# A change to a kernel

A Trainium2 kernel in raw Bass. Each change is traced through the code before it is run; then its result is given, and at the end why.

## The inputs

From the reference program:

~~~python
D_MODEL = 1024
BATCH = 1
SEQ = 512
DEPTH = 1
D_RNN = 1536
LRU_HEADS = 16
LRU_HEAD_DIM = D_RNN // LRU_HEADS
CONV_WIDTH = 4
LRU_C = 8.0
D_S5 = D_MODEL
S5_GROUP = 16
S5_GROUPS = D_S5 // S5_GROUP
S5_STATE = 64
S5_CHUNK = 128
SPLITS = (D_RNN, 2 * D_RNN, 2 * D_RNN + D_S5, 2 * D_RNN + D_S5 + D_MODEL)
D_IN = 2 * D_RNN + D_S5 + 2 * D_MODEL
N_EXPERTS = 64
TOP_K = 8
N_EXPERT_GROUPS = 8
TOPK_GROUPS = 4
D_EXPERT = 256
ROUTED_SCALE = 2.5
EXPERT_CHUNK = 8
D_PLE = 256
LN_EPS = 1e-5
ALPHA = (2 * DEPTH) ** 0.25
BETA = (8 * DEPTH) ** -0.25
kernel_name = 'hybrid_rglru_s5_moe_deepnorm'
~~~

The reference program's inputs, by name, type and shape:

~~~text
x: float32 [1, 512, 1024]
p: float32 [1, 1, 512, 256]
w_in: float32 [1, 1024, 6144]
conv_w: float32 [1, 4, 1536]
conv_b: float32 [1, 1536]
lru_wa: float32 [1, 16, 96, 96]
lru_ba: float32 [1, 16, 96]
lru_wx: float32 [1, 16, 96, 96]
lru_bx: float32 [1, 16, 96]
lru_lambda: float32 [1, 1536]
w_lru_out: float32 [1, 1536, 1024]
s5_a_re: float32 [1, 64, 64]
s5_a_im: float32 [1, 64, 64]
s5_b_re: float32 [1, 64, 64, 16]
s5_b_im: float32 [1, 64, 64, 16]
s5_c_re: float32 [1, 64, 16, 64]
s5_c_im: float32 [1, 64, 16, 64]
s5_d: float32 [1, 1024]
s5_log_dt: float32 [1, 64]
w_glu: float32 [1, 1024, 2048]
b_glu: float32 [1, 2048]
w_out: float32 [1, 1024, 1024]
ln1_g: float32 [1, 1024]
ln1_b: float32 [1, 1024]
router_w: float32 [1, 1024, 64]
router_bias: float32 [1, 64]
moe_w_gate: float32 [1, 64, 1024, 256]
moe_w_up: float32 [1, 64, 1024, 256]
moe_w_down: float32 [1, 64, 256, 1024]
shared_w_gate: float32 [1, 1024, 256]
shared_w_up: float32 [1, 1024, 256]
shared_w_down: float32 [1, 256, 1024]
ple_w: float32 [1, 256, 1024]
ple_gate_w: float32 [1, 1024, 1024]
ple_gate_b: float32 [1, 1024]
ln2_g: float32 [1, 1024]
ln2_b: float32 [1, 1024]
~~~

## The kernel

This version passes the check below. Parts that the changes do not touch are left out, as marked.

~~~python
import concourse.bass as bass
from concourse import mybir
from contextlib import ExitStack
import math
P = 128
T = 512
TT = T // P
D = 1024
KD = D // P
D_RNN = 1536
MR = D_RNN // P
NB = 4
ML = MR // NB
# ... lines 14 to 17 left out
NS = 64
L = 8
NC = T // L
NQ = G // 2
QB = NQ // NB
GB = G // NB
# ... lines 24 to 33 left out
OV = (T * K - E) // SL
NT = E + OV
LEVELS = (T - 1) // SL
NOROW = 2 * T
# ... lines 38 to 45 left out
INPUTS = ["x", "p", "w_in", "conv_w", "conv_b", "lru_wa", "lru_ba", "lru_wx", "lru_bx", "lru_lambda",
          "w_lru_out", "s5_a_re", "s5_a_im", "s5_b_re", "s5_b_im", "s5_c_re", "s5_c_im", "s5_d",
          "s5_log_dt", "w_glu", "b_glu", "w_out", "ln1_g", "ln1_b", "router_w", "router_bias",
          "moe_w_gate", "moe_w_up", "moe_w_down", "shared_w_gate", "shared_w_up", "shared_w_down",
          "ple_w", "ple_gate_w", "ple_gate_b", "ln2_g", "ln2_b"]
def decoder_layer(nc, A, out):
# ... lines 52 to 59 left out
    with ctx:
# ... lines 61 to 63 left out
        banks = [ctx.enter_context(nc.psum_tensor(f"bank{i}", [P, 512], f32)) for i in range(8)]
        def dram(name, shape, dt=f32):
            return nc.dram_tensor(name, shape, dt, kind="Internal").ap()
        u_dram = dram("u_dram", (T, D))
        k_dram = dram("k_dram", (NB, GB, GP, (2 * L - 1) * GP))
        x1_dram = dram("x1_dram", (T, D))
        acc_dram = dram("acc_dram", (T, D))
# ... lines 71 to 73 left out
        def at(off, cols, rows_=P):
            assert off + cols <= COLS, (off, cols)
            return arena[0:rows_, off:off + cols]
# ... lines 77 to 80 left out
        def part(name, off, n, width):
            assert off % 8 == 0 and off + n * width <= COLS
            t = nc.alloc_sbuf_tensor_at(name, (P, n * width), f32r, offset=arena_at + 4 * off)
            return t[:, :].rearrange("p (k t) -> p k t", k=n)
        def plain(name, off, n, width):
            assert off % 8 == 0 and off + n * width <= COLS
            t = nc.alloc_sbuf_tensor_at(name, (P, n * width), f32, offset=arena_at + 4 * off)
            return t[:, :].rearrange("p (k t) -> p k t", k=n)
        def tile_parts(name, offs):
            return [part(f"{name}{k}", o, 1, T)[:, 0] for k, o in enumerate(offs)]
# ... lines 91 to 93 left out
        chan = new(112)
        c_lru = new(2 * MR)
        lnt = new(8 * MR)
        eps_t = new(8)
        x_off = top[0]
        xT = new(KD * T).rearrange("p (k t) -> p k t", k=KD)
        late = top[0]
        xH = tile_parts("x_high", [late + k * T for k in range(KD)])
        xL = tile_parts("x_low", [x_off + k * T for k in range(KD)])
        new(KD * T)
        ylru_off = top[0]
        ylru = new(MR * T).rearrange("p (m t) -> p m t", m=MR)
        ys_off = top[0]
        ysT = new(KD * T).rearrange("p (m t) -> p m t", m=KD)
        mid = top[0]
        wa_at = [mid + m * 2 * KD * P for m in range(ML)]
        new(ML * 2 * KD * P)
        wa = [at(o, KD * P).rearrange("p (k c) -> p k c", k=KD) for o in wa_at]
        wa_lo = [part(f"wa_low{n}", o, KD, P) for n, o in enumerate(wa_at)]
        wa_hi = [part(f"wa_high{n}", o + KD * P, KD, P) for n, o in enumerate(wa_at)]
        bd = new(2 * ML * CB).rearrange("p (g k c) -> p g k c", g=2, k=ML)
        lru_off = top[0]
        xc = new(ML * T).rearrange("p (m t) -> p m t", m=ML)
        rr = new(ML * T).rearrange("p (m t) -> p m t", m=ML)
        ii = new(ML * T).rearrange("p (m t) -> p m t", m=ML)
        aa = new(ML * T).rearrange("p (m t) -> p m t", m=ML)
        s5_off = top[0]
# ... lines 121 to 141 left out
        V = new(4 * NQ).rearrange("p (c b q) -> p c b q", c=4, b=NB)
        new(2 * QB * NC + 4 * QB - 4 * NQ)
        Et = at(ys_off, NB * 2 * QB * NC).rearrange("p (b c q n) -> p b c q n", b=NB, c=2, q=QB)
# ... lines 145 to 153 left out
        te4 = [at(ylru_off + (ML + 2 * n) * T, NQ * NC // 2).rearrange("p (b q n) -> p b q n", b=NB, q=QB) for n in range(4)]
        wu = at(ylru_off, KD * D).rearrange("p (k c) -> p k c", k=KD)
        xtok0 = at(r_off, TT * D).rearrange("p (t d) -> p t d", t=TT)
        usb = at(rt_off, TT * D).rearrange("p (t d) -> p t d", t=TT)
# ... lines 158 to 163 left out
        pr = at(qc_off, (L + 1) * 2 * P, NQ).rearrange("p (j c x) -> p j c x", j=L + 1, c=2)
        sm = at(tmp_off + 256, 12 * P, NQ).rearrange("p (v x) -> p v x", v=12)
        ldt = at(tmp_off + 256 + 12 * P, 4, NQ)
        pq0, pq1 = (at(o, 4 * P, NQ).rearrange("q (j x) -> q j x", j=4) for o in (hp_off, hp_off + 512))
        PB = 2 * MR * P
        WB = 4 * KD * 2 * P + MR * 2 * P
# ... lines 170 to 178 stand in the diff
        wb_lo = [part(f"wb_low{n}", o, MR, P) for n, o in enumerate(wb_at)]
        wb_hi = [part(f"wb_high{n}", o + MR * P, MR, P) for n, o in enumerate(wb_at)]
        lH_off = mid + 2 * PB
        lH = tile_parts("lru_high", [lH_off + k * T for k in range(MR)])
        lL = tile_parts("lru_low", [ylru_off + k * T for k in range(MR)])
        yH = tile_parts("s5_high", [s5_off + k * T for k in range(KD - 1)] + [lH_off + MR * T])
        yL = tile_parts("s5_low", [ys_off + k * T for k in range(KD)])
# ... lines 186 to 192 stand in the diff
        tmpd = [at(b1 + 10240, D), at(tail + 4096, D)]
        acc = at(m_off, TT * D).rearrange("p (t d) -> p t d", t=TT)
        lnp = at(sg_off, 5 * D).rearrange("p (v d) -> p v d", v=5)
        wrt = at(tail + 5120, KD * E).rearrange("p (k e) -> p k e", k=KD)
        gu_at = (b1, tail, late + 4096, b0)
        gu_raw = [plain(f"gate_up{n}", o, 2 * KD, F) for n, o in enumerate(gu_at)]
# ... lines 199 to 201 left out
        dn = [plain(f"down{n}", o, 2, D) for n, o in enumerate(dn_at)]
        dn_row = [v.rearrange("p k c -> p (k c)") for v in dn]
        xg = [at(late + n * D, D, SL) for n in range(4)]
        xg_all = at(late, 4 * D, SL)
        xgT = at(tail + 4096, KD * SL).rearrange("p (k s) -> p k s", k=KD)
        xe_hi = part("rows_high", tail + 4096, KD, SL)
        xe_lo = part("rows_low", tail + 4096 + KD * SL, KD, SL)
        gu_hi = [part(f"gate_up_high{n}", o, 2, w)[:, :, 0:KD * F].rearrange("p w (k f) -> p w k f", k=KD)
                 for n, (o, w) in enumerate(((x_off, KD * F), (b1 + 8192, sg_off - b1 - 8192)))]
        gu_lo = [part(f"gate_up_low{n}", o, 2 * KD, F) for n, o in enumerate(gu_at)]
        heT = [at(b1 + 10240 + 512 * n, SL) for n in range(2)]
        heT_hi = [part(f"hidden_high{n}", b1 + 10336 + 512 * n, 1, SL)[:, 0] for n in range(2)]
        heT_lo = [part(f"hidden_low{n}", b1 + 10432 + 512 * n, 1, SL)[:, 0] for n in range(2)]
        dn_hi = [part(f"down_high{n}", o, 1, D)[:, 0] for n, o in enumerate((sg_off + 4 * D, m_off))]
        dn_lo = [part(f"down_low{n}", o, 1, D)[:, 0] for n, o in enumerate(dn_at)]
        hid_e = [at(tail + 5632 + n * F, F, SL) for n in range(2)]
        ohT = at(b1 + 10240, F).rearrange("p (k s) -> p k s", k=2)
        yb = [at(late + 8192 + n * D, D, SL) for n in range(2)]
# ... lines 220 to 253 left out
        eqp = at(x_off, TT * K * E).rearrange("p (t k e) -> p t k e", t=TT, k=K)
        pair = at(x_off + 2048, TT * EG * EG).rearrange("p (t a b) -> p t a b", t=TT, a=EG)
        pair2 = at(x_off + 2304, TT * EG * EG).rearrange("p (t a b) -> p t a b", t=TT, a=EG)
        in_tile = [at(x_off + t * K * NT, K * NT).rearrange("p (k n) -> p k n", k=K) for t in range(TT)]
        at_slot = [at(o, 2 * K * SL).rearrange("p (v k s) -> p v k s", v=2, k=K)
                   for o in (late, late + 2 * K * SL, sg_off, b0 + 6144)]
        s_x = [sem(f"x_tile_loaded{t}") for t in range(TT)]
        names = """ple_val wu2_loaded scaled last_ready rows_added col_seen sc_col  acc_stored slot_col  U2_turned b_val  rows_loaded s5_loaded bc_loaded wu_loaded const_ready xT_put xT_act xT_dve rows_put rows_kept
            bc_put bc_kept u_put u_kept u_stored dar_ready polar_ready
            powers_ready powers_put powers_kept lru_c_ready
            high_ready low_ready w_high w_split K_kept u2_loaded bd_loaded bd_zeroed U_put U_kept xproj_put conv_begun conv_done
# ... lines 265 to 271 stand in the diff
            sh_put sh_silu sh_hid sh_hT_put sh_hT sh_y_put sh_done texp_ready
            xT_e_put xT_e_high xT_e_low g_e_put silu_e hid_e hT_e_put hT_e_kept y_e_put y_e_act y_e_dve
             hT_e_high dn_e_high dn_e_low
             gu_e_high gu_e_low
             o_w         o_y_kept o_put o_act o_dve
            over_done out_ready out_stored""".split()
        S = {n: sem(n) for n in names}
        s_w = [sem(f"weights_loaded{n}") for n in range(4)]
# ... lines 280 to 293 left out
        w_in, w_glu, w_lo, w_out = A["w_in"][0], A["w_glu"][0], A["w_lru_out"][0], A["w_out"][0]
        x_tok = A["x"][0].rearrange("(t p) d -> p t d", p=P)
# ... lines 296 to 298 left out
        X_COL, G_COL, U_COL, GA_COL, GB_COL = 0, D_RNN, 2 * D_RNN, 2 * D_RNN + D, 2 * D_RNN + 2 * D
# ... lines 300 to 311 left out
        def _(sp):
            for t in range(TT):
                sp.dma_start(xtok0[:, t, :], x_tok[:, t, :]).then_inc(s_x[t], 16)
            srcs = [(A["conv_w"][0].rearrange("w (m p) -> (w m) p", p=P), 4 * MR)]
            srcs += [(A[n][0].rearrange("(m p) -> m p", p=P), MR) for n in ("conv_b",)]
            srcs += [(A[n][0].rearrange("h j -> (h j)").rearrange("(m p) -> m p", p=P), MR) for n in ("lru_ba", "lru_bx")]
            srcs += [(A["lru_lambda"][0].rearrange("(m p) -> m p", p=P), MR)]
            srcs += [(A["b_glu"][0].rearrange("(m p) -> m p", p=P), 2 * KD)]
# ... lines 320 to 323 left out
            sp.dma_start(drow, A["s5_d"][0].rearrange("(g j) -> g j", j=GP)).then_inc(S["rows_loaded"], 16)
            sp.dma_start(p_are, A["s5_a_re"][0].rearrange("(q h) n -> q (h n)", h=2)).then_inc(S["s5_loaded"], 16)
            sp.dma_start(p_aim, A["s5_a_im"][0].rearrange("(q h) n -> q (h n)", h=2)).then_inc(S["s5_loaded"], 16)
            sp.dma_start(ldt[:, 0:2], A["s5_log_dt"][0].rearrange("(q h) -> q h", h=2)).then_inc(S["s5_loaded"], 16)
            sp.dma_start(wu[:, :, 0:512], w_in_k[:, :, U_COL:U_COL + 512]).then_inc(S["wu_loaded"], 16)
            for c, n in enumerate(("s5_b_re", "s5_b_im")):
                sp.dma_start(braw[:, c].rearrange("p x j -> p (x j)"),
                             A[n][0].rearrange("(q h) n j -> q (h n j)", h=2)).then_inc(S["bc_loaded"], 16)
            for c, n in enumerate(("s5_c_re", "s5_c_im")):
                for h in range(2):
                    sp.dma_start(craw[c][:, :, h * NS:(h + 1) * NS],
                                 A[n][0].rearrange("(q h) j n -> h q j n", h=2)[h]).then_inc(S["bc_loaded"], 16)
            sp.dma_start(wu[:, :, 512:1024], w_in_k[:, :, U_COL + 512:U_COL + 1024]).then_inc(S["wu2_loaded"], 16)
            def load_a(col, b, m):
                c0 = col + b * CB + m * P
                sp.dma_start(wa[m], w_in_k[:, :, c0:c0 + P]).then_inc(s_w[m], 16)
            def load_bd(b):
                for g, n in enumerate(("lru_wa", "lru_wx")):
                    for h, i0, cnt_, t, p0 in PIECES:
                        sp.dma_start(bd[p0:p0 + cnt_, g, t, h * HD:(h + 1) * HD],
                                     A[n][0, b * (CB // HD) + h, i0:i0 + cnt_, :]).then_inc(S["bd_loaded"], 16)
# ... lines 345 to 357 left out
            for b in range(NB):
# ... lines 359 to 361 left out
                if b + 1 < NB:
# ... lines 363 to 372 left out
                if b + 1 < NB:
# ... lines 374 to 380 left out
            B_SRC = ((w_in_k, GA_COL), (w_in_k, GB_COL), (w_glu_k, D), (w_glu_k, 0))
            for n in range(5 * KD):
                m, w = divmod(n, 5)
                if n == 0:
                    sp.wait_ge(S["gproj_put"], MR)
                elif n == 2:
                    sp.wait_ge(S["h_ready"], NB)
                    sp.wait_ge(S["Y_put"], 2 * NB)
                elif n >= 4:
                    sp.wait_ge(S["b_val"], n - 3)
                if w < 4:
                    src, c0 = B_SRC[w]
# ... lines 393 to 417 stand in the diff
            def load_in(e, u, done):
                for w, src in enumerate((w_gate_e, w_up_e)):
                    sp.dma_start(gu_row[u][w], src[bass.ds(e, 1)].rearrange("o p x -> p (o x)")).then_inc(done, 16)
            def load_down(e, u, done):
                sp.dma_start(dn_row[u], w_down_e[bass.ds(e, 1)].rearrange("o p x -> p (o x)")).then_inc(done, 16)
            def load_expert(e, u, in_done, down_done):
                load_in(e, u, in_done)
# ... lines 425 to 430 left out
            sp.wait_ge(S["x1_stored"], 16 * TT)
# ... lines 432 to 468 left out
        def _(pool):
# ... lines 470 to 481 left out
            def low_part(w, lo, hi, n):
                pool.wait_ge(S["w_high"], n + 1)
                nc.gpsimd.tensor_tensor(lo, w, hi.bitcast(f32), ALU.subtract).then_inc(S["w_split"], 1)
            def low_b(n):
                nk = MR if n % 5 == 4 else KD
                low_part(wb[n % 4][:, 0:nk], wb_lo[n % 4][:, 0:nk], wb_hi[n % 4][:, 0:nk], 2 * MR + n)
            for m in range(ML):
                low_part(wa[m], wa_lo[m], wa_hi[m], m)
            for b in range(NB):
# ... lines 491 to 506 left out
                if b + 1 < NB:
# ... lines 508 to 515 left out
                if b + 1 < NB:
# ... lines 517 to 520 left out
            pool.wait_ge(S["b_val"], 5 * KD)
# ... lines 522 to 535 left out
            pool.wait_ge(S["res_put"], 2 * TT)
            nc.gpsimd.memset(xg_all, 0.0).then_inc(S["rows_zeroed"], 1)
            def gather(e, u, n):
# ... lines 539 to 541 left out
                nc.gpsimd.indirect_dma_start(
                    out=xg[u], out_offset=None, in_=x1_dram,
                    in_offset=bass.IndirectOffsetOnAxis(ap=idxcol[:, u:u + 1].bitcast(u32), axis=0),
                    bounds_check=T - 1, oob_is_err=False).then_inc(s_gath[u], 16)
            def add_rows(buf, e, n):
# ... lines 547 to 551 left out
                nc.gpsimd.indirect_dma_start(
                    out=acc_dram, out_offset=bass.IndirectOffsetOnAxis(ap=idxcol[:, 4:5].bitcast(u32), axis=0),
                    in_=yb[buf], in_offset=None, bounds_check=T - 1, oob_is_err=False,
                    compute_op=ALU.add).then_inc(S["rows_added"], 16)
            pool.wait_ge(S["idx_ready"], 1)
            pool.wait_ge(S["x1_stored"], 16 * TT)
# ... lines 558 to 590 left out
            for t in range(TT - 1):
                pool.wait_ge(S["scaled"], t + 1)
                nc.gpsimd.tensor_tensor(acc[:, t, :], acc[:, t, :], lnp[:, 3, :], ALU.add).then_inc(S["out_ready"], 1)
        mm = nc.tensor.matmul
        def mm3(dst, w_hi, w_lo, v_hi, v_lo, start, stop):
            mm(dst, w_hi, v_hi, start=start, stop=False)
            mm(dst, w_hi, v_lo, start=False, stop=False)
            return mm(dst, w_lo, v_hi, start=False, stop=stop)
        @block.tensor
        def _(pe):
# ... lines 601 to 617 left out
            def u_proj(n):
                hf, t = divmod(n, TT)
# ... lines 620 to 624 left out
                for k in range(KD):
                    last = mm(banks[(5 + n) % 8][:, :], xT[:, k, t * P:(t + 1) * P], wu[:, k, hf * 512:(hf + 1) * 512],
# ... lines 627 to 643 left out
            for n, v in enumerate((8, 10, 7, 3, 2)):
# ... lines 645 to 648 left out
            def x_proj(b, m):
                pe.wait_ge(S["w_split"], 2 * ML * b + m + 1)
                for k in range(KD):
                    if b == 0 and m == 0:
                        pe.wait_ge(S["low_ready"], k + 1)
                    last = mm3(banks[m][:, :], wa_hi[m][:, k], wa_lo[m][:, k], xH[k], xL[k], k == 0, k == KD - 1)
                last.then_inc(S["xproj_put"], 1)
            def b_product(v):
                m, j = divmod(v, 5)
                pe.wait_ge(S["w_split"], 2 * MR + v + 1)
                if v == 0:
                    pe.wait_ge(S["gates_kept"], 6 * NB)
                if v == 2:
                    pe.wait_ge(S["yT_kept"], 2 * NB)
                if v >= 8:
                    pm, pj = divmod(v - 8, 5)
                    if pj < 3:
                        pe.wait_ge(S["b_sig"], 3 * pm + pj + 1)
                    else:
                        pe.wait_ge(S["b_done"], pm + 1)
                hi, lo = wb_hi[v % 4], wb_lo[v % 4]
                nk = MR if j == 4 else KD
                for k in range(nk):
# ... lines 672 to 674 left out
                    last = mm3(banks[v % 8][:, :], hi[:, k], lo[:, k], vh, vl, k == 0, k == nk - 1)
                last.then_inc(S["b_val"], 1)
# ... lines 677 to 680 left out
            for b in range(NB):
                for m in range(1, ML):
                    x_proj(b, m)
                def g_proj(m):
# ... lines 685 to 687 left out
                    for k in range(KD):
                        last = mm3(banks[G_BANKS[m]][:, :], wa_hi[m][:, k], wa_lo[m][:, k], xH[k], xL[k],
# ... lines 690 to 710 left out
                for q in range(QB):
                    for c in range(2):
                        for h in range(2):
                            hs = slice(h * NS, (h + 1) * NS)
                            last = mm(banks[4 + 2 * h + q // 4][0:GP, (q % 4) * P:(q % 4 + 1) * P],
                                      bT[hs, c, b * QB + q, :], Q[hs, c, q, 0:L, :], start=(c == 0), stop=(c == 1))
# ... lines 717 to 720 left out
                for c in range(2):
                    for q in range(QB):
                        for h in range(2):
                            last = mm(banks[4 + c][h * NS:(h + 1) * NS, q * NC:(q + 1) * NC],
# ... lines 725 to 729 left out
                for n in range(2 * ML):
# ... lines 731 to 736 left out
                    for k in ks:
                        last = mm(banks[LRU_BANKS[n]][:, :], bd[:, g, k, m * P:(m + 1) * P], xc[:, k, :],
# ... lines 739 to 742 left out
                for q in range(QB):
                    for h in range(2):
                        mm(y_bank(h, q), U[:, 2 * q + h, :], M[:, 2 * q + h, :], start=(q % 4 == 0), stop=False)
                for j in range(2):
                    for c in range(2):
                        for q in range(4 * j, 4 * j + 4):
                            for h in range(2):
                                hs = slice(h * NS, (h + 1) * NS)
                                last = mm(y_bank(h, q), hp[hs, c, q, 0:NC], Q[hs, c, q, 1:L + 1, :],
                                          start=False, stop=(c == 1 and q % 4 == 3))
                    last.then_inc(S["Y_put"], 1)
                if b + 1 < NB:
# ... lines 755 to 765 left out
            def x1_turn(t):
                pe.wait_ge(S["x1_ready"], t + 1)
                if t:
                    pe.wait_ge(S["x1T_kept"], 2 * t)
                xv = x1[:, t, :].rearrange("p (d k) -> p k d", k=KD)
                for h in range(2):
                    for k in range(4):
                        last = tp(banks[4 + h][:, k * P:(k + 1) * P], xv[:, 4 * h + k, :], P)
                last.then_inc(S["x1T_put"], 1)
            def p_turn():
                pe.wait_ge(S["ple_loaded"], 48)
                for c in range(2):
                    for t in range(TT):
# ... lines 779 to 795 stand in the diff
                if hf and t:
                    x1_turn(t - 1)
            def ple_gate(t):
                for hf in range(2):
                    if t:
                        pe.wait_ge(S["pg_biased"], 2 * (t - 1) + hf + 1)
# ... lines 802 to 807 stand in the diff
            def ple_value(t):
                if t:
                    pe.wait_ge(S["ple_done"], t)
                else:
                    pe.wait_ge(S["res_added"], 2 * TT)
                    pe.wait_ge(S["pT_kept"], 2)
                for hf in range(2):
                    for k in range(2):
                        last = mm(banks[2 + hf][:, :], pT[:, k, t * P:(t + 1) * P], plew[:, k, hf * 512:(hf + 1) * 512],
# ... lines 817 to 819 left out
            def sh_in(t):
                for k in range(KD):
                    last = mm(banks[SH_BANKS[t]][:, :], x1T[:, k, t * P:(t + 1) * P], gu[3][:, k, :, :],
                              start=(k == 0), stop=(k == KD - 1))
                last.then_inc(S["sh_put"], 1)
            def route(t):
                pe.wait_ge(S["pT_kept"], 2)
                pe.wait_ge(S["x1T_kept"], 2 * t + 2)
                for k in range(KD):
                    last = mm(banks[6][:, t * E:(t + 1) * E], x1T[:, k, t * P:(t + 1) * P], wrt[:, k, :],
                              start=(k == 0), stop=(k == KD - 1))
                return last
            def ranks():
                pe.wait_ge(S["mask_ready"], 1)
                for t in range(TT):
                    for s in range(t + 1):
                        mm(banks[7][:, t * E:(t + 1) * E], strict if s == t else ones, mask[:, s, :], start=(s == 0), stop=(s == t))
                for s in range(TT):
                    last = mm(banks[7][:, TT * E:(TT + 1) * E], ones, mask[:, s, :], start=(s == 0), stop=(s == TT - 1))
                last.then_inc(S["router_put"], 1)
            def slot_table():
                for t in range(TT):
                    pe.wait_ge(S["picks_ready"], t + 1)
                    for k in range(K):
                        last = mm(banks[6][0:NT, 0:2 * SL], in_tile[t][:, k, :], at_slot[t][:, :, k, :],
                                  start=(t == 0 and k == 0), stop=(t == TT - 1 and k == K - 1))
                mm(banks[7][0:1, 400:448], texcol, ident[:, 0:48], start=True, stop=True).then_inc(S["table_put"], 1)
# ... lines 847 to 857 left out
            pe.wait_ge(S["pleg_loaded"], 16)
# ... lines 859 to 881 left out
            def sh_out(t):
# ... lines 883 to 885 left out
                for hf in range(2):
                    need(pe, "sh_done", 2 * (t - 1) + hf + 1)
                    for k in range(2):
                        last = mm(banks[6 + hf][:, :], hT[t % 2][:, k, :], dn[3][:, k, hf * 512:(hf + 1) * 512],
# ... lines 890 to 899 left out
            def gate_up(i, u):
# ... lines 901 to 904 left out
                for k in range(KD):
                    last = mm3(banks[2 + u % 2][0:SL, :], xe_hi[:, k], xe_lo[:, k], whi[:, k], wlo[:, k], k == 0, k == KD - 1)
# ... lines 907 to 914 left out
            def down(i, u):
# ... lines 916 to 920 left out
                for hf in range(2):
                    hs = slice(hf * 512, (hf + 1) * 512)
                    mm3(banks[5 + hf][0:SL, :], heT_hi[u % 2], heT_lo[u % 2], dn_hi[u % 2][:, hs], dn_lo[u % 4][:, hs], True, False)
                    last = mm(banks[5 + hf][0:SL, :], heT[u % 2], dn[u % 4][:, 1, hs], start=False, stop=True)
# ... lines 925 to 955 left out
            with pe.If(n_over > 0):
                with pe.Fori(0, OV) as i:
                    with pe.If(i < n_over):
# ... lines 959 to 966 left out
                        for k in range(KD):
                            last = mm(banks[2][0:SL, :], xgT[:, k, :], gu[0][:, k, :, :], start=(k == 0), stop=(k == KD - 1))
# ... lines 969 to 975 left out
                        for hf in range(2):
                            for k in range(2):
                                last = mm(banks[5 + hf][0:SL, :], ohT[:, k, 0:SL], dn[0][:, k, hf * 512:(hf + 1) * 512],
# ... lines 979 to 982 left out
        def _(act):
            def f(out_, in_, func, **kw):
                return nc.scalar.activation(out_, in_, func, **kw)
            for t in range(TT):
                act.wait_ge(S["xT_put"], 2 * t + 1)
                f(xT[:, 0:4, t * P:(t + 1) * P], banks[2 * t][:, :].rearrange("p (k x) -> p k x", k=4),
                  ACT.Copy).then_inc(S["xT_act"], 1)
# ... lines 990 to 998 left out
            f(lnt[:, MR:2 * MR], lnt[:, 0:MR], ACT.Exp, scale=-1.0).then_inc(S["polar_ready"], 1)
            for c in (1, 3):
                act.wait_ge(S["bc_put"], c + 1)
                f((bT if c < 2 else cT)[:, 1].rearrange("p q j -> p j q"), banks[1 + c][:, :].rearrange("p (j q) -> p j q", j=GP),
                  ACT.Copy).then_inc(S["bc_kept"], 1)
            def high_a(m, n):
                act.wait_ge(s_w[m], 16 * (n + 1))
                f(wa_hi[m], wa[m], ACT.Copy).then_inc(S["w_high"], 1)
            def high_b(n):
                before = 32 * NB if n % 4 < ML else 0
                nk = MR if n % 5 == 4 else KD
                act.wait_ge(s_w[n % 4], before + 16 * (n // 4 + 1))
                f(wb_hi[n % 4][:, 0:nk], wb[n % 4][:, 0:nk], ACT.Copy).then_inc(S["w_high"], 1)
# ... lines 1012 to 1014 left out
            for k in range(KD):
                f(xH[k], xT[:, k], ACT.Copy).then_inc(S["high_ready"], 1)
            for n in range(2 * TT):
                hf, t = divmod(n, TT)
                act.wait_ge(S["u_put"], n + 1)
                f(usb[:, t, hf * 512:(hf + 1) * 512], banks[(5 + n) % 8][:, :], ACT.Copy).then_inc(S["u_kept"], 1)
            act.wait_ge(S["lru_c_ready"], 1)
            for b in range(NB):
                for m in range(ML):
# ... lines 1024 to 1028 left out
                    f(xc[:, m, :], banks[m][:, :], ACT.Identity, scale=chan[:, 3 * MR + ch:3 * MR + ch + 1],
                      bias=chan[:, 4 * MR + ch:4 * MR + ch + 1]).then_inc(S["conv_begun"], 1)
                for s in range(2):
                    act.wait_ge(S["U_put"], 2 * b + s + 1)
                    f(U[:, 8 * s:8 * s + 8, :].rearrange("p g c -> p (g c)"), banks[4 + s][:, :], ACT.Copy).then_inc(S["U_kept"], 1)
                if b == 0:
                    act.wait_ge(S["u_stored"], 16)
                for j in range(4):
                    act.wait_ge(S["RT_put"], 4 * b + j + 1)
                    f(RT[:, 2 * j:2 * j + 2].rearrange("p q c x -> p (q c x)"), banks[4 + j][:, :], ACT.Copy).then_inc(S["RT_kept"], 1)
                high_a(1, 2 * b + 1)
                high_a(2, 2 * b + 1)
                for m in range(ML):
                    act.wait_ge(S["gproj_put"], ML * b + m + 1)
                    f(ylru[:, ML * b + m, :], banks[G_BANKS[m]][:, :], ACT.Gelu_apprx_tanh).then_inc(S["g_kept"], 1)
                    for n in range(4 if m == 0 else 0):
                        j, h = divmod(n, 2)
                        act.wait_ge(S["K_put"], 2 * b + j + 1)
                        f(Kp.rearrange("p (j q h) x -> p j q h x", q=4, h=2)[:, j, :, h, (L - 1) * GP:],
                          banks[4 + 2 * h + j][0:GP, :].rearrange("p (q x) -> p q x", q=4), ACT.Copy).then_inc(S["K_kept"], 1)
                if b + 1 < NB:
                    high_a(0, 2 * b + 2)
                for n in range(2 * ML):
                    g, m = divmod(n, ML)
                    ch = (5 + g) * MR + ML * b + m
                    act.wait_ge(S["gates_put"], 6 * b + n + 1)
                    f((rr, ii)[g][:, m, :], banks[LRU_BANKS[n]][:, :], ACT.Sigmoid, bias=chan[:, ch:ch + 1]).then_inc(S["gates_kept"], 1)
                    if n == 3 and b + 1 == NB:
                        high_b(0)
                if b + 1 < NB:
# ... lines 1059 to 1063 left out
                for m in range(ML):
# ... lines 1065 to 1067 left out
                    f(rr[:, m, :], rr[:, m, :], ACT.Tanh, scale=c_lru[:, MR + ch:MR + ch + 1]).then_inc(S["decay_ready"], 1)
# ... lines 1069 to 1078 left out
                for s in range(2):
                    act.wait_ge(S["yT_put"], 2 * b + s + 1)
                    f(ysT[:, 2 * b + s, :].rearrange("p (c l) -> p l c", l=L),
                      banks[4 + s][:, :].rearrange("p (l c) -> p l c", l=L), ACT.Copy).then_inc(S["yT_kept"], 1)
            act.drain()
            for k in range(KD):
                if k == KD - 1:
                    act.wait_ge(S["lru_done"], MR)
                f(yH[k], ysT[:, k], ACT.Copy).then_inc(S["high_ready"], 1)
# ... lines 1088 to 1090 left out
            for k in range(MR):
                f(lH[k], ylru[:, k], ACT.Copy).then_inc(S["high_ready"], 1)
                if k == 3:
                    high_b(4)
            for n in range(5 * KD):
                m, j = divmod(n, 5)
                if j == 0:
                    need(act, "b_done", m - 1)
                if j < 3:
                    act.wait_ge(S["b_val"], n + 1)
                    kw = {"bias": chan[:, 8 * MR + KD + m:8 * MR + KD + m + 1]} if j == 2 else {}
# ... lines 1102 to 1107 stand in the diff
                    f(x1T[:, 4 * h:4 * h + 4, t * P:(t + 1) * P], banks[4 + h][:, :].rearrange("p (k x) -> p k x", k=4),
                      ACT.Copy).then_inc(S["x1T_kept"], 1)
            for t in range(TT):
                act.wait_ge(S["var_ready"], t + 1)
                f(stats[:, 4 * t + 2:4 * t + 3], stats[:, 4 * t + 1:4 * t + 2], ACT.Sqrt, bias=eps_t[:, 0:1]).then_inc(S["std_ready"], 1)
                if t == 2:
                    act.wait_ge(S["pT_put"], 1)
                    for c in range(2):
                        f(pT[:, c, :], banks[6 + c][:, :], ACT.Copy).then_inc(S["pT_kept"], 1)
# ... lines 1117 to 1124 left out
            def rows_high(i, u):
                act.wait_ge(S["xT_e_put"], 4 * i + u + 1)
                for h in range(2):
                    f(xe_hi[:, 4 * h:4 * h + 4], banks[h][:, 0:4 * SL].rearrange("p (k x) -> p k x", k=4),
                      ACT.Copy).then_inc(S["xT_e_high"], 1)
            def gate_up_high(i, u):
                act.wait_ge(s_wgu[u % 4], 32 * i + 32 * (u // 4 + 1))
                wait(act, S["g_e_put"], 4 * i + u - 1)
                for k in range(2):
                    for w in range(2):
                        ks = slice(KD * w + 4 * k, KD * w + 4 * k + 4)
                        f(gu_hi[u % 2][:, w, 4 * k:4 * k + 4], gu_raw[u % 4][:, ks], ACT.Copy).then_inc(S["gu_e_high"], 1)
            def down_high(i, u):
# ... lines 1138 to 1141 left out
                f(dn_hi[u % 2], dn[u % 4][:, 0], ACT.Copy).then_inc(S["dn_e_high"], 1)
            def hid_high(i, u):
                act.wait_ge(S["hT_e_put"], 4 * i + u + 1)
                f(heT_hi[u % 2], banks[4][:, 0:SL], ACT.Copy).then_inc(S["hT_e_high"], 1)
            def y_kept(i, u):
                wait(act, S["rows_added"], 64 * i + 16 * (u - 1))
                act.wait_ge(S["y_e_put"], 4 * i + u + 1)
                f(yb[u % 2][:, 0:512], banks[5][0:SL, :], ACT.Copy).then_inc(S["y_e_act"], 1)
# ... lines 1150 to 1183 left out
            with act.If(n_over > 0):
                with act.Fori(0, OV) as i:
                    with act.If(i < n_over):
                        act.wait_ge(S["o_put"], 4 * i + 1)
                        f(xgT[:, 0:4, :], banks[0][:, 0:4 * SL].rearrange("p (k x) -> p k x", k=4), ACT.Copy).then_inc(S["o_act"], 1)
# ... lines 1189 to 1195 left out
        def _(dve):
            V_ = nc.vector
            def d():
                dve.drain()
            def tt(out_, a, b_, op):
                return V_.tensor_tensor(out_, a, b_, op)
            def ts(out_, a, s1, s2, op0, op1=ALU.bypass):
                return V_.tensor_scalar(out_, a, s1, s2, op0, op1)
            def stt(out_, a, s, b_, op0, op1):
                return V_.scalar_tensor_tensor(out_, a, s, b_, op0, op1)
# ... lines 1206 to 1210 left out
            for h in range(2):
                hs = slice(h * NS, (h + 1) * NS)
                ts(p_dar[:, hs], p_are[:, hs], ldt[:, 2 + h:3 + h], None, ALU.mult)
                ts(p_ph[:, hs], p_aim[:, hs], ldt[:, 2 + h:3 + h], None, ALU.mult)
# ... lines 1215 to 1220 left out
            stt(p_t1, p_t0, -C1, p_ph, ALU.mult, ALU.add)
            d()
            stt(p_t1, p_t0, -C2, p_t1, ALU.mult, ALU.add)
            d()
            stt(p_t1, p_t0, -C3, p_t1, ALU.mult, ALU.add)
# ... lines 1226 to 1228 left out
            stt(sm[:, 1, :], p_t1, -1.0, p_t1, ALU.mult, ALU.max)
# ... lines 1230 to 1232 left out
            V_.tensor_copy(chan, banks[0][:, 0:112])
            V_.tensor_copy(dT, banks[0][0:GP, P:P + G])
            d()
            lam = chan[:, 7 * MR:8 * MR]
            stt(lnt[:, 0:MR], lam, -1.0, lam, ALU.mult, ALU.max)
            d()
            dve.sem_inc(S["rows_kept"], 1)
            ex, w1, w2, w3, w4 = (lnt[:, n * MR:(n + 1) * MR] for n in (1, 2, 3, 4, 5))
# ... lines 1241 to 1255 left out
            stt(w3, w3, 2.0, w1, ALU.mult, ALU.mult)
# ... lines 1257 to 1261 left out
            ts(c_lru[:, MR:2 * MR], w3, 8.0, None, ALU.mult).then_inc(S["lru_c_ready"], 1)
# ... lines 1263 to 1308 left out
            def low(dst, v, hi, n):
                dve.wait_ge(S["high_ready"], n + 1)
                tt(dst, v, hi.bitcast(f32), ALU.subtract).then_inc(S["low_ready"], 1)
# ... lines 1312 to 1325 left out
            tt(bT[:, 0], w[0], w[1], ALU.subtract)
            tt(bT[:, 1], w[2], w[3], ALU.add)
            d()
            def tables_in(b):
                qs = slice(b * QB, (b + 1) * QB)
# ... lines 1331 to 1337 left out
                for c, (c0, c1, op) in enumerate(((0, 1, ALU.subtract), (1, 0, ALU.add))):
# ... lines 1339 to 1344 left out
            def tables_out(b):
                qs = slice(b * QB, (b + 1) * QB)
# ... lines 1347 to 1350 left out
                for c in range(2):
# ... lines 1352 to 1354 left out
                    if c == 0:
                        tt(Q[:, 0], x, y, ALU.subtract)
                    else:
                        stt(Q[:, 1].rearrange("p q j o -> p (q j o)"), tA, -1.0, tB, ALU.mult, ALU.subtract)
                    d()
                dve.sem_inc(S["Q_ready"], 1)
            def turns():
                V_.memset(Et[:, :, 0, :, 0:1], 1.0)
                V_.memset(Et[:, :, 1, :, 0:1], 0.0)
                V_.tensor_copy(V[:, 0], misc[:, 3, :].rearrange("p (b q) -> p b q", b=NB))
                V_.tensor_copy(V[:, 1], misc[:, 4, :].rearrange("p (b q) -> p b q", b=NB))
                d()
                n = 1
                while n < NC:
# ... lines 1369 to 1378 left out
                    tt(Et[:, :, 0, :, n:2 * n], a0, a1, ALU.subtract)
                    tt(Et[:, :, 1, :, n:2 * n], a2, a3, ALU.add)
                    if 2 * n < NC:
# ... lines 1382 to 1384 left out
                        tt(V[:, 0], V[:, 0], V[:, 3], ALU.subtract)
# ... lines 1386 to 1399 left out
            for b in range(NB):
                for m in range(ML):
                    ch = ML * b + m
                    dve.wait_ge(S["conv_begun"], ch + 1)
                    for s in range(1, 4):
                        wc = (3 - s) * MR + ch
                        ins = stt(xc[:, m, s:], banks[m][:, 0:T - s], chan[:, wc:wc + 1], xc[:, m, s:], ALU.mult, ALU.add)
# ... lines 1407 to 1422 left out
                tt(a2, a2, a3, ALU.subtract)
# ... lines 1424 to 1432 left out
                tt(hr, a0, a2, ALU.subtract)
# ... lines 1434 to 1438 left out
                if b + 1 < NB:
                    d()
                    tables_in(b + 1)
                for m in range(ML):
                    ch = ML * b + m
                    dve.wait_ge(S["square_ready"], ch + 1)
                    stt(rr[:, m], xc[:, m], 1.0, rr[:, m], ALU.add, ALU.mult).then_inc(S["mult2_ready"], 1)
# ... lines 1446 to 1456 left out
                    tt(ylru[:, ch], ylru[:, ch], rr[:, m], ALU.mult).then_inc(S["lru_done"], 1)
                if b + 1 < NB:
                    tables_out(b + 1)
            d()
            dve.wait_ge(S["yT_kept"], 2 * NB)
            for k in range(KD):
# ... lines 1463 to 1479 stand in the diff
                    V_.bn_stats(bs[:, 6 * h:6 * h + 6], v[:, h * 512:(h + 1) * 512])
                d()
                V_.bn_aggr(stats[:, 4 * t:4 * t + 2], bs).then_inc(S["var_ready"], 1)
            def scale(v, t, gb, n):
                dve.wait_ge(S["std_ready"], n)
                V_.reciprocal(stats[:, 4 * t + 3:4 * t + 4], stats[:, 4 * t + 2:4 * t + 3])
                d()
                ts(v, v, stats[:, 4 * t:4 * t + 1], stats[:, 4 * t + 3:4 * t + 4], ALU.subtract, ALU.mult)
                d()
                return tt(v, v, lnp[:, gb, :], ALU.mult)
            for t in range(TT):
                dve.wait_ge(s_x[t], 32)
                for hf in range(2):
                    n = 2 * t + hf
                    hs = slice(hf * 512, (hf + 1) * 512)
                    dve.wait_ge(S["res_put"], n + 1)
                    stt(x1[:, t, hs], x1[:, t, hs], ALPHA, banks[n % 4][:, :], ALU.mult, ALU.add).then_inc(S["res_added"], 1)
# ... lines 1497 to 1503 stand in the diff
            dve.wait_ge(S["x1T_put"], TT)
            V_.tensor_copy(x1T[:, 4:8, (TT - 1) * P:T], banks[5][:, :].rearrange("p (k x) -> p k x", k=4)).then_inc(S["x1T_kept"], 1)
            dve.wait_ge(S["score_ready"], 1)
            dve.wait_ge(S["const_ready"], 2)
            tt(biased, score, bc(rbias, 1, TT), ALU.add)
            d()
# ... lines 1510 to 1538 left out
            for t in range(TT):
                V_.match_replace(repl[:, t, :], top8[:, t, :], biased[:, t, :], -3 * BIG)
                V_.max_index(idx8[:, t, :].bitcast(u32), top8[:, t, :], biased[:, t, :])
            d()
            ts(mask, repl, -2 * BIG, None, ALU.is_lt)
            V_.tensor_copy(idx8f, idx8.bitcast(u32))
            d()
# ... lines 1546 to 1551 stand in the diff
                v = tmpd[t % 2]
                dve.wait_ge(S["pg_sig"], t + 1)
                dve.wait_ge(S["ple_val"], t + 1)
                for hf in range(2):
                    hs = slice(hf * 512, (hf + 1) * 512)
                    tt(v[:, hs], v[:, hs], banks[2 + hf][:, :], ALU.mult)
                d()
                stt(acc[:, t, :], x1[:, t, :], ALPHA, v, ALU.mult, ALU.add).then_inc(S["ple_done"], 1)
# ... lines 1560 to 1598 left out
            tt(cbase, ovi, ovc, ALU.subtract)
# ... lines 1600 to 1604 left out
            tt(cbase, cbase, e128, ALU.subtract)
# ... lines 1606 to 1622 left out
            stt(place[:, 0], tilef, -float(SL), slotf, ALU.mult, ALU.add)
            d()
            stt(place[:, 1], tilef, float(TURN), place[:, 0], ALU.mult, ALU.add)
# ... lines 1626 to 1632 left out
            stt(inf_, sixteens[:, 1], -float(NDMA), place[:, 1], ALU.mult, ALU.add)
            d()
            stt(inf_, sixteens[:, 0], float(NDMA), inf_, ALU.mult, ALU.add)
# ... lines 1636 to 1667 left out
            def sh_add(t):
                for hf in range(2):
                    hs = slice(hf * 512, (hf + 1) * 512)
                    dve.wait_ge(S["sh_y_put"], 2 * t + hf + 1)
                    tt(acc[:, t, hs], acc[:, t, hs], banks[6 + hf][:, :], ALU.add).then_inc(S["sh_done"], 1)
            def rows_low(i, u):
                for h in range(2):
                    ks = slice(4 * h, 4 * h + 4)
                    dve.wait_ge(S["xT_e_high"], 8 * i + 2 * u + h + 1)
                    tt(xe_lo[:, ks], banks[h][:, 0:4 * SL].rearrange("p (k x) -> p k x", k=4), xe_hi[:, ks].bitcast(f32),
                       ALU.subtract).then_inc(S["xT_e_low"], 1)
            def gate_up_low(i, u):
                for k in range(2):
                    for w in range(2):
                        ks = slice(KD * w + 4 * k, KD * w + 4 * k + 4)
                        dve.wait_ge(S["gu_e_high"], 16 * i + 4 * u + 2 * k + w + 1)
                        tt(gu_lo[u % 4][:, ks], gu_raw[u % 4][:, ks], gu_hi[u % 2][:, w, 4 * k:4 * k + 4].bitcast(f32),
                           ALU.subtract).then_inc(S["gu_e_low"], 1)
# ... lines 1686 to 1689 left out
            def expert(i, u, more=True):
# ... lines 1691 to 1693 left out
                stt(hid_e[u % 2], hid_e[u % 2], gateT[:, bass.ds(4 * i + u, 1)],
# ... lines 1695 to 1698 left out
                tt(dn_lo[u % 4], dn[u % 4][:, 0], dn_hi[u % 2].bitcast(f32), ALU.subtract).then_inc(S["dn_e_low"], 1)
# ... lines 1700 to 1704 left out
                tt(heT_lo[u % 2], banks[4][:, 0:SL], heT_hi[u % 2].bitcast(f32), ALU.subtract).then_inc(S["hT_e_kept"], 1)
# ... lines 1706 to 1753 left out
            tt(acc[:, TT - 1, :], acc[:, TT - 1, :], lnp[:, 3, :], ALU.add).then_inc(S["last_ready"], 1)
# ... lines 1755 to 1768 left out
~~~

## The check

Each version is built for the chip and then run in the instruction-level simulator with its race detector on. The run must end, and the outputs must be finite and agree with the reference within bounds. A version can fail by a data race, a semaphore race, a deadlock, NaN or inf, wrong values, a read of memory that it has not written, or a refusal by the build. The simulator fills memory that was never written with NaN and refuses most reads of bytes that still belong to an earlier tile.

## Change 1, to the kernel above

~~~diff
--- before.py
+++ after.py
@@ -170,9 +170,8 @@
         b0 = late + (MR + KD) * T
         b1 = b0 + WB
         m_off = b0 + 2 * WB
-        merged = at(m_off, KD * T).rearrange("p (m t) -> p m t", m=KD)
         sg_off = m_off + KD * T
-        sg = [[at(sg_off + (5 * n + j) * T, T) for j in range(5)] for n in range(2)]
+        sg = [[at(sg_off + (3 * n + j) * T, T) for j in range(3)] for n in range(2)]
         tail = sg_off + 10 * T
         wb_at = [mid, mid + PB, tail, tail + PB]
         wb = [at(o, MR * P).rearrange("p (k c) -> p k c", k=MR) for o in wb_at]
@@ -186,7 +185,13 @@
         x1 = at(tail, TT * D).rearrange("p (t d) -> p t d", t=TT)
         x1T = at(late + 4096, KD * T).rearrange("p (k t) -> p k t", k=KD)
         plew = at(late + 8192, 2 * D).rearrange("p (k c) -> p k c", k=2)
-        wout = at(x_off, KD * D).rearrange("p (k c) -> p k c", k=KD)
+        mg_hi_at = [s5_off - 1792 + m * T for m in range(3)] + [sg_off + (6 + m) * T for m in range(4)] + [s5_off]
+        mg_hi = tile_parts("merged_high", mg_hi_at)
+        mg_lo = tile_parts("merged_low", [m_off + m * T for m in range(KD)])
+        wout = [plain(f"wout{k}", x_off + k * D, 1, D)[:, 0] for k in range(KD)]
+        wout_lo = [part(f"wout_low{k}", x_off + k * D, 1, D)[:, 0] for k in range(KD)]
+        wout_hi = [part(f"wout_high{k}", o, 1, D)[:, 0]
+                   for k, o in enumerate([mid + n * D for n in range(4)] + [ys_off + n * D for n in range(4)])]
         pleg = at(b1, KD * D).rearrange("p (k c) -> p k c", k=KD)
         ptok = at(b1 + 8192, TT * 2 * P).rearrange("p (t c) -> p t c", t=TT)
         pT = at(b1 + 9216, 2 * T).rearrange("p (k t) -> p k t", k=2)
@@ -265,7 +270,7 @@
             R_ready RT_put RT_kept gproj_put g_kept Q_ready K_put K_ready k_stored M_loaded S_put h_ready
             gates_put gates_kept decay_ready square_ready ix_ready mult2_ready mult_ready lru_done
             Y_put Y_kept yT_put yT_kept
-            b_sig b_done wout_loaded lnp_loaded pleg_loaded
+            b_sig b_done wout_high wout_low lnp_loaded lnp2_loaded pleg2_loaded pleg_loaded
             ple_loaded shared_loaded res_put res_added var_ready std_ready x1_ready x1_stored
             x1T_put x1T_kept pT_put pT_kept router_put score_ready mask_ready rows_zeroed
             picks_ready table_put table_kept tokT_put idx_ready ple_put pg_biased pg_sig ple_done
@@ -393,25 +398,35 @@
                     sp.dma_start(wb[n % 4][:, 0:KD], src[:, :, c0 + P * m:c0 + P * (m + 1)]).then_inc(s_w[n % 4], 16)
                 else:
                     sp.dma_start(wb[n % 4], w_lo_k[:, :, P * m:P * (m + 1)]).then_inc(s_w[n % 4], 16)
+            sp.wait_ge(S["w_high"], 2 * MR + 5 * KD)
             sp.wait_ge(S["b_val"], 5 * KD - 3)
-            sp.dma_start(wout, w_out.rearrange("(k p) c -> p k c", p=P)).then_inc(S["wout_loaded"], 16)
+            for k in range(KD):
+                sp.dma_start(wout[k], w_out[k * P:(k + 1) * P, :]).then_inc(s_w[k // 2], 16)
             sp.wait_ge(S["b_val"], 5 * KD)
             for t in range(TT):
                 sp.dma_start(x1[:, t, :], x_tok[:, t, :]).then_inc(s_x[t], 16)
             sp.dma_start(rbias, A["router_bias"][0].partition_broadcast(P)).then_inc(S["lnp_loaded"], 16)
             sp.wait_ge(S["b_done"], KD)
-            for v, n in enumerate(("ln1_g", "ln1_b", "ln2_g", "ln2_b", "ple_gate_b")):
-                sp.dma_start(lnp[:, v, :], A[n][0].partition_broadcast(P)).then_inc(S["lnp_loaded"], 16)
+            ln_rows = ("ln1_g", "ln1_b", "ln2_g", "ln2_b", "ple_gate_b")
+            for v in range(3):
+                sp.dma_start(lnp[:, v, :], A[ln_rows[v]][0].partition_broadcast(P)).then_inc(S["lnp_loaded"], 16)
             sp.dma_start(plew, A["ple_w"][0].rearrange("(p k) c -> p k c", k=2)).then_inc(S["ple_loaded"], 16)
             sp.dma_start(ptok, A["p"][0, 0].rearrange("(t p) c -> p t c", p=P)).then_inc(S["ple_loaded"], 16)
             sp.dma_start(wrt, A["router_w"][0].rearrange("(p k) e -> p k e", k=KD)).then_inc(S["ple_loaded"], 16)
-            sp.dma_start(pleg, A["ple_gate_w"][0].rearrange("(p k) c -> p k c", k=KD)).then_inc(S["pleg_loaded"], 16)
+            pleg_k = A["ple_gate_w"][0].rearrange("(p k) c -> p k c", k=KD)
+            sp.dma_start(pleg[:, 0:5], pleg_k[:, 0:5]).then_inc(S["pleg_loaded"], 16)
+            for t in range(TT - 1):
+                sp.wait_ge(S["x1_ready"], t + 1)
+                sp.dma_start(x1_dram[t * P:(t + 1) * P, :], x1[:, t, :]).then_inc(S["x1_stored"], 16)
+            sp.wait_ge(S["res_put"], 2 * TT)
+            sp.dma_start(pleg[:, 5:KD], pleg_k[:, 5:KD]).then_inc(S["pleg2_loaded"], 16)
+            for v in range(3, 5):
+                sp.dma_start(lnp[:, v, :], A[ln_rows[v]][0].partition_broadcast(P)).then_inc(S["lnp2_loaded"], 16)
             for w, n in enumerate(("shared_w_gate", "shared_w_up")):
                 sp.dma_start(gu_row[3][w], A[n][0].rearrange("(p k) f -> p (k f)", k=KD)).then_inc(S["shared_loaded"], 16)
             sp.dma_start(dn_row[3], A["shared_w_down"][0].rearrange("(p k) c -> p (k c)", k=2)).then_inc(S["shared_loaded"], 16)
-            for t in range(TT):
-                sp.wait_ge(S["x1_ready"], t + 1)
-                sp.dma_start(x1_dram[t * P:(t + 1) * P, :], x1[:, t, :]).then_inc(S["x1_stored"], 16)
+            sp.wait_ge(S["x1_ready"], TT)
+            sp.dma_start(x1_dram[(TT - 1) * P:T, :], x1[:, TT - 1, :]).then_inc(S["x1_stored"], 16)
             w_gate_e = A["moe_w_gate"][0].rearrange("e (p k) f -> e p (k f)", k=KD)
             w_up_e = A["moe_w_up"][0].rearrange("e (p k) f -> e p (k f)", k=KD)
             w_down_e = A["moe_w_down"][0].rearrange("e (p k) c -> e p (k c)", k=2)
@@ -779,17 +794,19 @@
                         last = tp(banks[6 + c][:, t * P:(t + 1) * P],
                                   ptok[:, t, :].rearrange("p (d k) -> p k d", k=2)[:, c, :], P)
                 last.then_inc(S["pT_put"], 1)
-            pe.wait_ge(S["wout_loaded"], 16)
             pe.wait_ge(S["b_done"], KD - 1)
             for n in range(2 * TT):
                 t, hf = divmod(n, 2)
                 if n >= 4:
                     pe.wait_ge(S["res_added"], n - 3)
                 for k in range(KD):
+                    if n == 0:
+                        pe.wait_ge(S["wout_low"], k + 1)
                     if n == 0 and k == KD - 1:
                         pe.wait_ge(S["b_done"], KD)
-                    last = mm(banks[n % 4][:, :], merged[:, k, t * P:(t + 1) * P], wout[:, k, hf * 512:(hf + 1) * 512],
-                              start=(k == 0), stop=(k == KD - 1))
+                    ts_, hs = slice(t * P, (t + 1) * P), slice(hf * 512, (hf + 1) * 512)
+                    last = mm3(banks[n % 4][:, :], mg_hi[k][:, ts_], mg_lo[k][:, ts_], wout_hi[k][:, hs], wout_lo[k][:, hs],
+                               k == 0, k == KD - 1)
                 last.then_inc(S["res_put"], 1)
                 if hf and t == 2:
                     p_turn()
@@ -802,6 +819,8 @@
                     else:
                         pe.wait_ge(S["res_added"], 2 * TT)
                     for k in range(KD):
+                        if t == 0 and hf == 0 and k == 5:
+                            pe.wait_ge(S["pleg2_loaded"], 16)
                         last = mm(banks[hf][:, :], x1T[:, k, t * P:(t + 1) * P], pleg[:, k, hf * 512:(hf + 1) * 512],
                                   start=(k == 0), stop=(k == KD - 1))
                     last.then_inc(S["ple_put"], 1)
@@ -1102,6 +1121,11 @@
                     f(sg[m % 2][j], banks[n % 8][:, :], ACT.Sigmoid, **kw).then_inc(S["b_sig"], 1)
                 if 0 < n < 5 * KD - 4:
                     high_b(n + 4)
+                if n in (5 * KD - 4, 5 * KD - 3, 5 * KD - 2):
+                    act.wait_ge(S["b_val"], n + 1)
+                    for k in {5 * KD - 4: range(3), 5 * KD - 3: range(3, 4), 5 * KD - 2: range(4, KD)}[n]:
+                        act.wait_ge(s_w[k // 2], (32 * NB if k // 2 < ML else 0) + 16 * 5 * KD // 4 + 32)
+                        f(wout_hi[k], wout[k], ACT.Copy).then_inc(S["wout_high"], 1)
             def x1_kept(t, halves):
                 act.wait_ge(S["x1T_put"], t + 1)
                 for h in halves:
@@ -1463,17 +1487,29 @@
                 low(yL[k], ysT[:, k], yH[k], KD + k)
             for k in range(MR):
                 low(lL[k], ylru[:, k], lH[k], 2 * KD + k)
+            def wout_split(k):
+                dve.wait_ge(S["wout_high"], k + 1)
+                tt(wout_lo[k], wout[k], wout_hi[k].bitcast(f32), ALU.subtract).then_inc(S["wout_low"], 1)
             for m in range(KD):
                 s = sg[m % 2]
+                if m == KD - 1:
+                    for k in range(4):
+                        wout_split(k)
                 dve.wait_ge(S["b_sig"], 3 * m + 3)
                 dve.wait_ge(S["b_val"], 5 * m + 4)
-                stt(s[3], banks[(5 * m + 3) % 8][:, :], chan[:, 8 * MR + m:8 * MR + m + 1], s[2], ALU.add, ALU.mult)
+                stt(s[2], banks[(5 * m + 3) % 8][:, :], chan[:, 8 * MR + m:8 * MR + m + 1], s[2], ALU.add, ALU.mult)
+                if m == KD - 1:
+                    for k in range(4, KD):
+                        wout_split(k)
                 dve.wait_ge(S["b_val"], 5 * m + 5)
-                tt(s[4], banks[(5 * m + 4) % 8][:, :], s[0], ALU.mult)
-                d()
-                tt(s[3], s[3], s[1], ALU.mult)
-                d()
-                tt(merged[:, m], s[3], s[4], ALU.add).then_inc(S["b_done"], 1)
+                tt(s[0], banks[(5 * m + 4) % 8][:, :], s[0], ALU.mult)
+                d()
+                tt(s[2], s[2], s[1], ALU.mult)
+                d()
+                tt(mg_hi[m], s[2], s[0], ALU.add)
+                tt(s[2], s[2], s[0], ALU.add)
+                d()
+                tt(mg_lo[m], s[2], mg_hi[m].bitcast(f32), ALU.subtract).then_inc(S["b_done"], 1)
             def moments(v, t):
                 bs = lnt[:, 12 * t:12 * t + 12]
                 for h in range(2):
@@ -1497,7 +1533,7 @@
                 d()
                 moments(x1[:, t, :], t)
                 if t == 0:
-                    dve.wait_ge(S["lnp_loaded"], 16 * 6)
+                    dve.wait_ge(S["lnp_loaded"], 16 * 4)
                 scale(x1[:, t, :], t, 0, t + 1)
                 d()
                 tt(x1[:, t, :], x1[:, t, :], lnp[:, 1, :], ALU.add).then_inc(S["x1_ready"], 1)
@@ -1546,6 +1582,8 @@
             dve.sem_inc(S["mask_ready"], 1)
             def ple_bias(t, hf):
                 hs = slice(hf * 512, (hf + 1) * 512)
+                if t == 0 and hf == 0:
+                    dve.wait_ge(S["lnp2_loaded"], 32)
                 dve.wait_ge(S["ple_put"], 2 * t + hf + 1)
                 tt(tmpd[t % 2][:, hs], banks[hf][:, :], lnp[:, 4, hs], ALU.add).then_inc(S["pg_biased"], 1)
             def ple(t):
~~~

### Trace

**Step 1. Hunks in order.**
- Layout: `merged` goes. `sg` shrinks to 2×3 slots.
- New views: `mg_hi`, `mg_lo`, `wout[k]`, `wout_lo[k]`, `wout_hi[k]`.
- Semaphores: `wout_loaded` goes; `wout_high`, `wout_low`, `lnp2_loaded`, `pleg2_loaded` come.
- SP: a `w_high` wait, eight `wout` loads on `s_w`, and `lnp`, `pleg`, shared weights and x1 stores reordered.
- PE: the residual uses `mm3` with `wout_low` waits; `ple_gate` gains a wait at k==5.
- ACT: `wout_hi` copies at n = 36, 37, 38.
- DVE: `wout_split`, `s[0]`/`s[2]` in place, hi/lo merged output, `lnp_loaded` 64, a `lnp2_loaded` wait.

**Step 2. Addresses, in fp32 columns.** From x_off: late +4096, ylru_off +8192, ys_off +14336, mid +18432. `wa` takes 6144, `bd` 2304 and the four LRU arrays 6144, so s5_off = mid+14592. PB = 3072 and WB = 11264. Then b0 = late+10240 = ys_off, b1 = mid+7168, m_off = mid+18432, sg_off = mid+22528, tail = mid+27648. All added offsets are multiples of 8, as `part` asserts.

**Step 3. Does `mg_hi` land on live data?**
- m=0..2 take mid+12800..14336. `yH[7]` ends at lH_off+6144+512 = mid+12800, so it only touches. The old `ii`/`aa` bytes there are dead once DVE has finished the LRU loop and reached this one.
- m=3..6 take sg_off+3072..5120, slots 6..9. `sg` now fills slots 0..5, and tail begins at slot 10.
- m=7 takes s5_off..+512, which is `yH[0]`. Products 37 and 38 read it last; the write follows `b_val` ≥ 40.

`mg_lo` sits exactly where `merged` sat.

**Step 4. Does loading `wout` overwrite x operands?** It covers x_off..+8192, which is `xL` and `xH`. Their last readers are j=0,1 of m=7, products 35 and 36. `sp.wait_ge(S["b_val"], 5 * KD - 3)` is 37, so both are finished.

**Step 5. Can the shared `s_w` counts be met by the wrong load?** SP first waits `w_high` 2*12+40 = 64. Twenty-four come from `high_a`, forty from `high_b`; the last, `high_b(39)`, is issued at n=35. Every earlier ACT wait on `s_w` has therefore passed before a `wout` increment exists. Counts: for index 0..2, 128+160+32 = 320; for index 3, 160+32 = 192. Two loads share each semaphore, and the target is the full sum. A DMA semaphore means landed only at its full count, as the Trainium skill's DMA page says, and the full sum is what is waited for.

**Step 6. `wout_hi` overwrites which weights?**
- k=0..2: mid..mid+3072, exactly `wb` buffer 0, last product 36; the ACT wait at n=36 is `b_val` 37.
- k=3: mid+3072..4096, in buffer 1, product 37; the wait at n=37 is 38.
- k=4..7: ys_off..+4096, which is `yL`, read through product 38; the wait at n=38 is 39.

Pool's reads of those weights precede through `w_split` and PE.

**Step 7. Is there a wait cycle near the end of the gate loop?** Product 37 needs `b_done` 6, product 38 `b_sig` 19, product 39 `b_sig` 20. All come before DVE's m=7 work. ACT at n=35 needs `b_done` 6. DVE at m=7 waits `wout_high` 4, supplied by ACT at n=37 after `b_val` 38. It then waits `wout_high` 8, supplied after `b_val` 39. None of these need anything DVE has yet to do. SP's `w_high` 64 needs load 39, issued just before. The chain always advances.

**Step 8. DVE arithmetic.** `stt` and the `s[0]` product write in place; `d()` stands before `s[2]` is multiplied, and another before the sums. `tt(mg_hi[m], s[2], s[0], ALU.add)` is followed by `tt(s[2], s[2], s[0], ALU.add)` with no drain. Does the second spoil the first's input? For these two instructions it is a write-after-read, and the second op itself reads `s[2]` and overwrites it in place. The Vector page has a held-back next op start when the pipe empties; that, when overlapped, the later write trails the earlier read of the same element is likely, but the page does not say it. The true read-after-write, `mg_lo` from `s[2]` and `mg_hi`, has a `d()`. ACT reuses the slots only after `b_done`, which the final op raises. The split sums to the full fp32 value.

**Step 9. `wout_split`** writes `wout_lo[k]` over `wout[k]` element for element, after ACT's read is signalled. Each operand pair in `mm3` is f32r, with 128 stationary columns and 512 moving: legal, one bank. At n=0 PE waits `wout_low` k+1. Bank 0 last held product 32, consumed before `b_done` 7; banks 1 and 2 held 33 and 34, also m=6. Bank 3 held 35, read before `b_done` 8, which n=0 takes at k=7.

**Step 10. Later loads over the new operands.** `lnp` rows 0..2 fill sg_off..+3072 after `b_done` 8; rows 3 and 4 cover `mg_hi[3..6]` and wait `res_put` 8. `pleg[:, 0:5]` ends at mid+12288, below `mg_hi[0]`; planes 5..7 reach mid+15360 and wait `res_put` 8. `gu_row[3]` at b0 covers `wout_hi[4..7]` and now also comes after `res_put` 8. `plew` ends at ys_off. `ptok` starts at mid+15360. x1 starts at tail. `x1T` starts at x_off+8192, where `wout_lo` ends.

**Step 11. Counts after the reorder.** `lnp_loaded`: rbias plus three rows = 64, matching `16 * 4`. Rows 3 and 4 give 32, waited before `lnp[:, 4]` is read. Row 3's final users follow that DVE wait, Pool through `scaled`. PE takes `pleg2_loaded` at the first k=5. The `x1_stored` total stays 64.

**Step 12. Does SP's earlier `x1_ready` wait block its own supplies?** `x1_ready` 1..3 needs `res_put` up to 6, `lnp` rows 0 and 1, and ACT's std. `p_turn` needs `ple_loaded` 48, issued beforehand. The delayed loads feed only PLE and the shared expert. SP advances.

**Step 13. Unprinted.** The positions of `rbias`, `dn_at[3]` and the routing constants written after `b_val` 40 are left out; whether any lies in mid..mid+4096 beside `wout_hi[0..3]` cannot be told.

**Step 14. Weighing.** No printed line yields a fault. The riskiest access is `wout_hi` overwriting weights and `yL` while the products end; the `b_val` waits at n = 36, 37, 38 close it. The remaining doubt is unseen placement. The forecast is a pass.

Verdict before the run: it passes the check (chance of passing: 82 in 100).

### Result

The version passed the check. It also gave the right result on a Trainium2 chip.

## Why change 1 passed

A near version failed with a semaphore race:

~~~text
SemaphoreRace: SP (I-448) increments semaphore 239:weights_loaded1 from 288 to 304 and is not ordered after Activation (I-5781)'s wait for it >= 288, which can be met by SP (I-440) (incremented it to 288) and also by this update: on hardware the wait may pass after either.
~~~

From that version to this one:

~~~diff
--- before.py
+++ after.py
@@ -399,4 +399,5 @@
                 else:
                     sp.dma_start(wb[n % 4], w_lo_k[:, :, P * m:P * (m + 1)]).then_inc(s_w[n % 4], 16)
+            sp.wait_ge(S["w_high"], 2 * MR + 5 * KD)
             sp.wait_ge(S["b_val"], 5 * KD - 3)
             for k in range(KD):
~~~

The place most easily broken is the reuse of `s_w` for the `wout` loads. `high_b(37)` waits on `s_w[1]` for 32*4 + 16*(37//4 + 1) = 288. The tenth `wb` load on that semaphore brings it to 288, and the `wout` load for k = 2 takes it from 288 to 304.

The near version had only `sp.wait_ge(S["b_val"], 5 * KD - 3)`, which is 37. That shows products 0 to 36 finished, so `high_b(36)` ran, but says nothing of `high_b(37)`. The message reports this on `weights_loaded1`: the Activation wait is likely that of `high_b(37)`, I-440 likely load 37, and I-448 likely the `wout` load for k = 2.

The added line `sp.wait_ge(S["w_high"], 2 * MR + 5 * KD)` waits for 64: 24 increments from `high_a` and 40 from `high_b`. The last, `high_b(39)`, is issued at n = 35, after the waits of 37 and 38, so every old wait on `s_w` has passed before a `wout` load starts.

The rule is the message's: an increment that can also meet a wait must be ordered after it, or after the increments that the wait counted. The Trainium skill's DMA page warns of the same with two DMAs in flight on one semaphore. The near version on a chip: not run.

The trace in hindsight. The forecast was right. Step 5 decided it: it recounted 24 + 40 = 64, placed `high_b(39)` at n = 35, and concluded that every earlier ACT wait passes before a `wout` increment exists. This is what the near version lacked. Step 6 gave the `b_val` waits that protect the overwritten weights, and step 7 showed that the new wait closes no cycle. One sentence of step 12 is false: the delayed loads do not feed only PLE and the shared expert, because `lnp` row 3 is `ln2_b`, which the last additions of the kernel read as `lnp[:, 3, :]`. The conclusion of step 12 stands, since neither `x1_ready` nor `res_put` needs that row.

Step 13 rested on left-out lines, the places of `rbias`, `dn_at[3]` and the routing constants. The pass settles that doubt for the simulator's checks, and the correct chip result shows no harm in that run. Step 14 named `wout_hi` over the weights as riskiest; the near run shows the shared semaphore was the tighter place.

To carry over. When a change adds DMA loads to a semaphore that earlier waits still use, check that the issuing queue first waits for proof that every earlier wait on it has passed, or that the increments which those waits count have landed. A count of finished consumers that stops short of the last loads, as `b_val` 37 does here, is not that proof.
